# A change to a kernel

A Trainium2 kernel in raw Bass. Each change is traced through the code before it is run; then its result is given, and at the end why.

## The inputs

From the reference program:

~~~python
D_MODEL = 1024
BATCH = 1
SEQ = 512
DEPTH = 2
CHUNK = 64
Q_BLOCK = 128
EPS = 1e-6
GLA_HEADS = 4
GLA_DK = 64
GLA_DV = 128
GLA_RANK = 16
GLA_TAU = 16.0
DSA_HEADS = 4
DSA_HD = 128
IDX_HEADS = 8
IDX_HD = 64
TOPK_MAX = 256
DIFF_HEADS = 4
DIFF_HD = 64
BR_W = 512
N_BRANCH = 3
SIZES = [
    GLA_HEADS * GLA_DK, GLA_HEADS * GLA_DK, GLA_HEADS * GLA_DV, GLA_RANK, BR_W,
    DSA_HEADS * DSA_HD, DSA_HEADS * DSA_HD, DSA_HEADS * DSA_HD,
    IDX_HEADS * IDX_HD, IDX_HD, IDX_HEADS, BR_W,
    DIFF_HEADS * 2 * DIFF_HD, DIFF_HEADS * 2 * DIFF_HD, DIFF_HEADS * 2 * DIFF_HD, BR_W,
    N_BRANCH * D_MODEL,
]
N_IN = int(sum(SIZES))
SPLIT_AT = [int(s) for s in np.cumsum(SIZES)[:-1]]
F32 = jnp.float32
MIX_WIDTH = D_MODEL
POOL_WIDTH = D_MODEL // 2
POOL_WINDOWS = (2, 4, 8, 16)
POOL_GROUPS = len(POOL_WINDOWS)
POOL_GC = POOL_WIDTH // POOL_GROUPS
HEAD_DIM = 64
NSA_HEADS = (MIX_WIDTH - POOL_WIDTH) // HEAD_DIM
KV_GROUPS = 2
CMP_LEN = 32
CMP_STRIDE = 16
def setup_inputs(seed=0):
    out = dict(first_inputs(seed))
    for name, value in second_inputs(seed + 1).items():
        if name != "x":
            out[name + "_2"] = value
    return out
def setup_inputs(seed=0):
    import zlib
    import numpy as np
    out = dict(_drawn_inputs(seed))
    spreads = {}
    factors = {'gla_norm_g': 5.658,
     'dsa_qn_g': 8.0,
     'dsa_kn_g': 8.0,
     'diff_qn_g': 6.488,
     'diff_kn_g': 6.386,
     'diff_lq1': 3.253,
     'diff_lk1': 4.669,
     'b_mod_2': 3.077,
     'norm1_2': 7.665,
     'q_norm_2': 8.0,
     'k_norm_2': 8.0}
    for name, (base, spread) in spreads.items():
        noise = np.random.default_rng([zlib.crc32(name.encode()), seed]).standard_normal(out[name].shape)
        drawn = base * np.exp(spread * noise) if base else spread * noise
        out[name] = __import__('jax').numpy.asarray(drawn.astype(out[name].dtype))
    for name, factor in factors.items():
        out[name] = (out[name] * factor).astype(out[name].dtype)
    return out
~~~

## The kernel

This version passes the check below. Parts that the changes do not touch are left out, as marked.

~~~python
import numpy as np
from contextlib import ExitStack
import concourse.bass as bass
from concourse import mybir
ALU = mybir.AluOpType
ACT = mybir.ActivationFunctionType
F32 = mybir.dt.float32
F32R = mybir.dt.float32r
BF16 = mybir.dt.bfloat16
I32 = mybir.dt.int32
AX = mybir.AxisListType.X
P = 128
DEPTH = 2
T = 512
TILES = T // P
D = 1024
KC = D // P
CHUNK = 64
EPS = 1e-6
NEG = -(2.0 ** 100)
TAKEN = -3.0e38
UNSEEN = -1.0e38
C_GQ, C_GK, C_GV, C_GA, C_GZ = 0, 256, 512, 1024, 1040
C_BQ, C_BK, C_BV, C_IQ, C_IK, C_IW, C_BZ = 1552, 2064, 2576, 3088, 3600, 3664, 3672
C_CQ, C_CK, C_CV, C_CZ, C_GATE = 4184, 4696, 5208, 5720, 6232
GLA_RANK, GLA_DK, GLA_TAU, IDX_HEADS, TOPK = 16, 64, 16.0, 8, 128
E_U, E_Q, E_K, E_V = 0, 512, 1024, 1408
N_V = 408
N_CMP, CMP_LEN, CMP_STRIDE = 31, 32, 16
FF_GROUPS = 8
RING, SPLIT = 6, 5
MODS = 2
WIDTH = [P * (t + 1) for t in range(TILES)]
AT = [sum(WIDTH[:t]) for t in range(TILES)]
MANY = [2, 2, 1, 1]
QUADS = [(t, j, p) for t in range(TILES) for j in range(2) for p in range(0, 4, MANY[t])]
SCRATCH = 4
MOD_STEPS = 48
MOD_FIRST = 61
COLS = {}
def _cols():
    n = 0
    for l in range(DEPTH):
        for name, k in (("norm_g", 8), ("dsa_q", 1), ("dsa_k", 1), ("diff_q", 1), ("diff_k", 1),
                        ("norm1", 8), ("norm2", 8), ("pool_scale", 4)):
            COLS[name, l] = n
            n += k
    return n
N_COLS = _cols()
def unit(name, l, block, col, n, slices, rows=D, w="w_in", row0=0, act="h"):
    quarters, chunks = (1, KC) if name == "small" else (rows // 256, 2)
    return dict(name=name, l=l, block=block, col=col, n=n, slices=slices, quarters=quarters, chunks=chunks,
                w=w, row0=row0, act=act)
def tok(n=512, c0=0):
    return [("tok", t, c0, n) for t in range(TILES)]
def feat(blocks=4, c0=0):
    return [("feat", b, c0 + b * P, P) for b in range(blocks)]
def halves():
    return [(f"feat{half}", b, b * P, P) for half in range(2) for b in range(4)]
FIRST = """
# ... lines 61 to 114 left out
SECOND = """
# ... lines 116 to 145 left out
def steps(order, l, named):
    out = []
    for word in order.split():
        kind, *rest = word.rstrip("/").split(".")
        rest = [int(x) if x.isdigit() else x for x in rest]
        if kind in named:
            out.append(("front" if word.endswith("/") else "sweep", named[kind], *rest))
        elif kind == "evac":
            out.append((kind, named[rest[0]], *rest[1:]))
        else:
            out.append((kind, l, *rest))
    return out
def make_timeline(blocks=(1, 2), layers=DEPTH):
    line, units = [], []
    named = {}
    def sweeps(u):
        units.append(u)
        i = len(units) - 1
        named[u["name"]] = i
        return [("sweep", i, p, q) for p in range(len(u["slices"]) // 2) for q in range(u["quarters"])]
    def norm_head(stage, first, then=[]):
        two = lambda kind, pair: [(kind, stage, 2 * pair), (kind, stage, 2 * pair + 1)]
        stats = lambda pair: two("stats", pair) + [("scale", stage, pair)]
        last = line[-4:]
        if last and all(x[0] == "sweep" for x in last):
            del line[-4:]
            line.extend(stats(0) + last[0:3] + two("turn", 0) + last[3:4] + stats(1))
            line.extend(first[0:3] + two("turn", 1) + first[3:4] + then + first[4:])
        else:
            line.extend(stats(0) + [("columns",)] + two("stats", 1) + two("turn", 0) + [("scale", stage, 1)])
            line.extend(first[0:2] + two("turn", 1) + first[2:4] + [("constants",)] + then + first[4:])
    if 1 in blocks:
        for l in range(layers):
            U = lambda name, col, n, slices, **k: sweeps(unit(name, l, 1, col, n, slices, **k))
# ... lines 180 to 189 left out
            def branch(b):
                for c in range(2):
                    U(f"gate{b}{c}", C_GATE + b * D + c * 512, 512, tok())
                    U(f"br{b}{c}", c * 512, 512, tok(), rows=512, w=f"w_br{b}", act="y")
# ... lines 194 to 203 left out
    if 2 in blocks:
        for l in range(layers):
            U = lambda name, col, n, slices, **k: sweeps(unit(name, l, 2, col, n, slices, **k))
# ... lines 207 to 229 left out
        for n, step in enumerate(line):
# ... lines 231 to 236 left out
        after = {}
# ... lines 238 to 243 left out
        for n, step in enumerate([None] + old):
# ... lines 245 to 248 left out
    for step in line:
# ... lines 250 to 260 left out
MOVED = {"act": """prob_turn.b.0.0>logit_exp.b.0.2 cq.1.1>prob_turn.b.1.1 decay3.2>decay3.3 mix0.0.2>mix0.0.1
# ... lines 262 to 268 left out
def orders(line, units):
    own = {"pe": line}
    for engine, moved in MOVED.items():
        own[engine] = seq = list(line)
        for l in sorted({u["l"] for u in units}):
            named = {u["name"]: i for i, u in enumerate(units) if u["l"] == l}
            for pair in moved.split():
                step, place = (steps(word, l, named)[0] for word in pair.split(">"))
                seq.remove(step)
                seq.insert(seq.index(place) + 1, step)
    return own
class Ledger:
    def __init__(self, known=None):
        self.count, self.events, self.known = {}, {}, known
        self.sems, self.banks, self.last = {}, {}, {}
    def mark(self, sem, *keys, by=1):
        self.sems[sem.name] = sem
        self.count[sem.name] = self.count.get(sem.name, 0) + by
        for key in keys:
            self.note(key, sem)
        return by
    def note(self, key, sem):
        assert key not in self.events, key
        self.events[key] = (sem.name, self.count[sem.name])
    def now(self, sem):
        return self.count[sem.name]
    def at(self, *key):
        if self.known is None:
            return 1
        return self.known.events[key if len(key) > 1 else key[0]][1]
    def place(self, *key):
        if self.known is None:
            return self.any, 1
        name, value = self.known.events[key if len(key) > 1 else key[0]]
        return self.by_name[name], value
ROOTS = 7
BANK_RINGS = {"proj": ((0,), (1,), (2,), (3,)), "aux": ((4,), (5,), (6,)), "out": ((7,),),
              "logit": ((0, 1), (2, 3)), "logit0": ((2, 3),), "low": ((0,), (1,)), "pair": ((4, 5),), "aux6": ((6,),),
              "logit_b": ((4,), (5,)), "logit_c": ((4, 5),), "turn": ((4,), (5,), (6,), (7,))}
def build(nc, a, out, known=None, blocks=(1, 2), layers=DEPTH):
# ... lines 309 to 315 left out
    G = len(stream)
    last_use, unread, first = {}, {}, 0
    for k, step in enumerate(line):
        if step[0] == "sweep":
            last_use[start[step[1]] + step[3]] = k
    for k, step in enumerate(line):
# ... lines 322 to 325 left out
    L = Ledger(known)
    bank_of = known.banks if known else L.banks
    scr_slot, scr_prev, n, holder = {}, {}, 0, {}
    for step in line:
# ... lines 330 to 340 left out
        elif step[0] in ("k_rot", "q_rot", "cmp_key"):
# ... lines 342 to 349 left out
    def y_free(step):
        _, l, m, t = step
        if m == "c":
            return [("turned", ("key_turn", l, "ck", TILES - 1))]
        prev = scr_prev["scr", step]
        return [] if prev is None else [("free", prev)]
    def y_at(l, m, t):
        return ybuf[:, t] if m == "c" else scr[:, scr_slot["scr", ("y_tok", l, m, t)]]
    with ExitStack() as ctx:
        def sb(name, shape, dt=F32):
            return ctx.enter_context(nc.sbuf_tensor(name, shape, dt))
        def semaphore(name):
            return ctx.enter_context(nc.semaphore(name))
        product, act_high, act_result = semaphore("product"), semaphore("act_high"), semaphore("act_result")
        dve_result, pool_low = semaphore("dve_result"), semaphore("pool_low")
        const_loaded, x_loaded, old_x_loaded = semaphore("const_loaded"), semaphore("x_loaded"), semaphore("old_x_loaded")
        first_x_loaded = semaphore("first_x_loaded")
        late_loaded = semaphore("late_loaded")
        vec_loaded, cmp_loaded, rates_loaded = semaphore("vec_loaded"), semaphore("cmp_loaded"), semaphore("rates_loaded")
        mod_loaded, raw_loaded = [semaphore(f"mod_loaded{i}") for i in range(MODS)], [semaphore(f"raw_loaded{i}") for i in range(RING)]
        cmp_w_loaded = semaphore("cmp_w_loaded")
        x_saved, stored = semaphore("x_saved"), semaphore("stored")
        L.any = product
        L.by_name = {sem.name: sem for sem in (product, act_high, act_result, dve_result, pool_low, x_loaded, first_x_loaded, *raw_loaded)}
        mark, note, at, place, now = L.mark, L.note, L.at, L.place, L.now
        xm = sb("xm", [P, TILES, D])
        hTh, hTl = sb("hTh", [P, KC, T], F32R), sb("hTl", [P, KC, T], F32R)
        with nc.sbuf_tensor("yarena", [P, 16 * 256], F32) as yarena:
            pass
        yTh, yTl = sb("yTh", [P, 4, T], F32R), sb("yTl", [P, 4, T], F32R)
        with nc.sbuf_tensor("raw", [P, RING, 2, 512], F32) as raw:
# ... lines 381 to 391 left out
        with nc.sbuf_tensor("arena", [P, 64 * 256], F32) as arena:
# ... lines 393 to 397 left out
        with nc.sbuf_tensor("bands", [P, 640], F32) as bands:
# ... lines 399 to 404 left out
        stat = sb("stat", [P, 8, 32])
        nsm = sb("nsm", [P, 4, 32])
# ... lines 407 to 410 left out
        ps = ctx.enter_context(nc.psum_tensor("ps", [P, 8, 512], F32))
# ... lines 412 to 416 left out
        def region(kb, *shape, of=None):
            n = int(np.prod(shape))
            v = (arena if of is None else of)[:, kb * 256:kb * 256 + n]
            names = "abcd"[:len(shape)]
            if len(shape) > 1:
                v = v.rearrange(f"p ({' '.join(names)}) -> p {' '.join(names)}",
                                **{m: s for m, s in zip(names[1:], shape[1:])})
            return v
# ... lines 425 to 428 left out
        PR = {"b": region(48, 2, 1, 512), "c": region(16, 2, 2, 512)}
        PT = {"b": region(40, 4, 512), "c": region(24, 4, 512)}
# ... lines 431 to 441 left out
        S = region(40, 2, 8, 128)
# ... lines 443 to 446 left out
        kT4, cT, cd, ktk = region(0, 4, T), region(8, 4, T), region(16, 4, 512), region(24, 4, 384)
        rot, qtk, qT8 = region(30, 4, 128), region(32, 4, 512), region(40, 4, T)
        cw, cX = region(0, 2, 16, 64, of=yarena), region(8, 2, 16, 2, 31, of=yarena)
        w2s = region(61, 2, 64)[0:64]
        utk, vt = region(48, 4, 512), region(56, 4, 256)
        V4, cS, PTc = region(60, 2, 64), region(62, 256), tokr[:, :, :].rearrange("p g (n q) -> p g n q", n=4)
        grow, poolw = region(8, D), region(12, 4, P)
        small4 = region(14, 512)
        silk, silv, kcT = small4[:, 0:64], small4[:, 64:320], small4[:, 320:384]
        PP, PP0 = region(32, 2, 2, 512), region(24, 2, 2, 256)
        PPT = [region(0, 4, 2, 4, P, of=yarena), region(16, 4, 2, 4, P)]
        ffacc, grow2 = region(0, TILES, D, of=arena2), region(16, D, of=arena2)
        hgain = glag[:, :, :].rearrange("p l (j n) -> p (l j) n", j=2)
        F = [(yTh, yTl), (f2h, f2l)]
        SS = {"ek": 4, "eq": 5, "bq": 0, "bk": 1, "cq": 2, "ck": 3}
        def q_scale(m, t, h):
            n = parts[m] * (4 * t + h)
            return stat[:, SS[m + "q"], n:n + parts[m]]
        def ppt_free(l, t, j):
            return ("value2", l, t - 1, j) if t else ("turned", ("cmp_turn", l, TILES - 1)) if j else ("hidden", l, 1)
        def prob_of(t, n):
            return (PP if t else PP0)[:, n % 2]
        def ppt_copy(t, j, p, b0):
            if MANY[t] == 2:
                return (PPT[j][:, 0:t + 1, p // 2].rearrange("p c h q -> p c (h q)"), ps[:, b0:b0 + t + 1])
            dst = PPT[j][:, 0:t + 1, p // 2, 2 * (p % 2):2 * (p % 2) + 2].rearrange("p c o q -> p o c q")
            return dst, ps[:, b0:b0 + 2, 0:WIDTH[t]].rearrange("p o (c q) -> p o c q", q=P)
        def piece(buffer, slot, u):
            v = buffer[:, slot].rearrange("p c n -> p (c n)")
            return v.rearrange("p (c n) -> p c n", c=u["chunks"])[:, :, 0:u["n"]]
        def col(name, l, k=0, n=1):
            c = COLS[name, l] + k
            return colT[:, c:c + n]
        def y_parts(step):
            _, l, m, t = step
            y = y_at(l, m, t)
            if m != "a":
                return [(y, ps[:, bank_of.get(("value", l, m, t), 0)], z_[m][:, t])]
            heads = lambda v, odd: v.rearrange("p (n o d) -> p n o d", n=2, o=2)[:, :, odd]
            return [(heads(y, odd), ps[:, bank_of.get((("gla_out", l, t), odd), 0), 0:256].rearrange("p (n d) -> p n d", n=2),
                     heads(z_[m][:, t], odd)) for odd in range(2)]
# ... lines 488 to 494 left out
        def _(sp):
# ... lines 496 to 525 left out
            def load_mod(m):
                l, k = m // MOD_STEPS, m % MOD_STEPS
                if m == 1:
                    sp.wait_ge(dve_result, at("c_act"))
                if m >= MODS:
                    sp.wait_ge(dve_result, at("mod", m - MODS))
                sp.dma_start(modw[:, m % MODS], a["w_mod_2"][l, P * k:P * k + P, :])\
                    .then_inc(mod_loaded[m % MODS], mark(mod_loaded[m % MODS], ("modw", m), by=16))
# ... lines 534 to 536 left out
            for step in line:
# ... lines 538 to 566 left out
                elif step[0] == "layer":
# ... lines 568 to 571 left out
                    elif 1 in blocks:
                        sp.wait_ge(product, at("merged_turned", layers - 1, 0))
                    vl = lambda dst, src: sp.dma_start(dst, src).then_inc(vec_loaded, mark(vec_loaded, by=16))
                    vl(rot, a["rot"].rearrange("(t p) n -> p t n", p=P))
                    if l == 0:
# ... lines 577 to 629 left out
        def _(pe):
            turn = {}
            def bank(ring, key):
                n = turn.get(ring, 0)
                turn[ring] = n + 1
                b = BANK_RINGS[ring][n % len(BANK_RINGS[ring])]
                for x in b:
                    if x in L.last:
                        pe.wait_ge(*place("free", L.last[x]))
                    L.last[x] = key
                L.banks[key] = b[0]
                return ps[:, b[0]:b[0] + 2] if len(b) == 2 else ps[:, b[0]]
            def turn4(dst, src, n=4):
                for c in range(n):
                    last = pe.transpose(dst[:, c * P:(c + 1) * P], src[:, c * P:(c + 1) * P], ident)
                return last
# ... lines 646 to 703 left out
            for step in own["pe"]:
# ... lines 705 to 799 left out
                elif kind == "logits":
                    _, l, m, t, h = step
                    W = WIDTH[t]
# ... lines 803 to 842 left out
                elif kind == "q_rope":
                    _, l, t = step
                    b = bank("aux", step)
                    pe.wait_ge(dve_result, at("roped_q", l, t))
                    turn4(b, tokr[:, t % 2]).then_inc(product, mark(product, ("turned", step)))
                elif kind == "cmp_turn":
# ... lines 849 to 885 left out
                elif kind == "pool_band":
                    _, l, g = step
                    b = bank("aux6", step)
                    pe.wait_ge(vec_loaded, at("rope_loaded", l))
                    for t in range(TILES):
                        pe.wait_ge(act_result, at("utk", l, t))
# ... lines 892 to 928 left out
                elif kind == "pair_logits":
                    _, l, t, j, p = step
                    W = WIDTH[t]
# ... lines 932 to 965 left out
                        last = pe.transpose(b[:, 0, g * P:(g + 1) * P], cS[:, g * P:(g + 1) * P], ident)
                    last.then_inc(product, mark(product, ("turned", step)))
                elif kind == "pair_value":
                    _, l, t, j = step
                    if j == 0:
                        if t == 0:
                            pe.wait_ge(dve_result, at("rooted", l, "eq", 1))
                            pe.wait_ge(dve_result, at("rooted", l, "cmp"))
                        bank("out", ("o", l, t))
                    b = ps[:, L.banks["o", l, t]]
                    if j == 0:
                        pe.wait_ge(act_result, at("PTc", l, t))
                        pe.wait_ge(act_result, at("V4", l))
# ... lines 979 to 998 left out
        def _(act):
            def high(g):
                u = stream[g][0]
                act.wait_ge(*place("raw", g))
                if g >= SPLIT:
                    act.wait_ge(product, at("used", g - SPLIT))
                act.activation(piece(wh, g % SPLIT, u), piece(raw, g % RING, u), ACT.Copy)\
                    .then_inc(act_high, mark(act_high, ("high", g)))
            made, seen_sweep = [0], [next(x for x in line if x[0] == "sweep")]
            def scratch(key):
                if scr_prev[key] is not None:
                    act.wait_ge(*place("free", scr_prev[key]))
                return scr[:, scr_slot[key]]
# ... lines 1012 to 1088 left out
            for step in own["act"]:
# ... lines 1090 to 1106 left out
                elif kind == "stats":
# ... lines 1108 to 1114 left out
                    squared = scr[:, 2 * (t % 2):2 * (t % 2) + 2].rearrange("p a n -> p (a n)") if opening else xn[:, t % 2]
                    act.activation(squared, xm[:, t], ACT.Square, accum_out=stat[:, 7, t:t + 1])\
                        .then_inc(act_result, mark(act_result, ("ss", stage, t)))
                    if opening and t % 2 == 1:
# ... lines 1119 to 1123 left out
                elif kind == "scale":
                    _, stage, pair = step
                    act.wait_ge(dve_result, at("root", step))
                    act.activation(xn[:, 0], xm[:, 2 * pair], ACT.Copy, scale=nsm[:, 3, 0:1])\
                        .then_inc(act_result, mark(act_result, ("xn", stage, 2 * pair)))
                elif kind == "turn":
                    _, stage, t = step
                    for hb in range(2 * (t % 2)):
                        for t2 in (t - 1, t):
                            st = ("turn", stage, t2)
                            act.wait_ge(dve_result, at("h32", st, hb))
                            act.activation(hTh[:, 4 * hb:4 * hb + 4, t2 * P:(t2 + 1) * P],
                                           ps[:, bank_of.get((st, hb), 0)].rearrange("p (c n) -> p c n", c=4), ACT.Copy)\
                                .then_inc(act_result, mark(act_result, ("hh", st, hb)))
                elif kind in ("q_turn", "key_turn"):
                    _, l, m, t = step
                    m = m[0]
                    r = "q" if kind == "q_turn" else "k"
                    dst = (qT if r == "q" else kT)[m][:, :, t * P:(t + 1) * P]
                    name = {"b": "dsa_", "c": "diff_"}[m] + r
                    act.wait_ge(product, at("turned", step))
# ... lines 1145 to 1275 left out
                elif kind == "pair_exp":
# ... lines 1277 to 1284 left out
                    elif n in (4, 5):
                        act.wait_ge(dve_result, at("roped_q", l, TILES - 1))
                    else:
                        act.wait_ge(product, at("prob_turned", l, n - 2))
# ... lines 1289 to 1324 left out
        def _(dve):
            def rsqrt(y, v, room=None, *keys):
                m, n = v.shape[0], v.shape[-1]
                half, tmp, root = nsm[0:m, 2, 0:n], nsm[0:m, 3, 0:n], y if room is None else room[:, 0:n]
                dve.tensor_scalar(root.bitcast(I32), v.bitcast(I32), -0.5, float(0x5f3759df), ALU.mult, ALU.add)\
                    .then_inc(dve_result, mark(dve_result))
                dve.wait_ge(dve_result, now(dve_result))
                dve.tensor_scalar(half, v, -0.5, None, ALU.mult).then_inc(dve_result, mark(dve_result))
                dve.wait_ge(dve_result, now(dve_result))
                for r in range(3):
                    dve.tensor_tensor(tmp, root, half, ALU.mult).then_inc(dve_result, mark(dve_result))
                    dve.wait_ge(dve_result, now(dve_result))
                    dve.tensor_tensor(tmp, tmp, root, ALU.mult).then_inc(dve_result, mark(dve_result))
                    dve.wait_ge(dve_result, now(dve_result))
                    dve.scalar_tensor_tensor(y if r == 2 else root, tmp, 1.5, root, ALU.add, ALU.mult)\
                        .then_inc(dve_result, mark(dve_result, *(keys if r == 2 else ())))
                    dve.wait_ge(dve_result, now(dve_result))
            def evacuate(i, s):
# ... lines 1343 to 1349 left out
                    if s == 0:
                        dve.memset(gaT[64:96, :], 1.0).then_inc(dve_result, mark(dve_result, ("ones_row", l)))
                    dve.wait_ge(act_result, at("small", l, s))
                    dve.tensor_copy(ikT[64:128, 256 * s:256 * s + 256], b[0:64, 0:256])\
                        .then_inc(dve_result, mark(dve_result, ("keys", l, s), free))
                elif name in ("ek", "eq"):
                    nh, c = (4, 0) if name == "ek" else (8, 16)
                    dve.wait_ge(act_result, at("sq", i, s))
                    dve.wait_ge(dve_result, at("h", ("a", l), TILES - 1, 1))
                    dve.tensor_reduce(ps[:, ROOTS, c + idx * nh:c + (idx + 1) * nh],
                                      scr[:, scr_slot[key], 0:64 * nh].rearrange("p (h d) -> p h d", h=nh), AX, ALU.add)\
                        .then_inc(dve_result, mark(dve_result, ("sumsq", l, name, idx), ("free", key)))
                elif name == "ev":
                    dve.wait_ge(act_result, at("gates_tanh", l, idx))
                    dve.tensor_scalar(gts[:, idx], gts[:, idx], 1.0, 0.5, ALU.add, ALU.mult)\
                        .then_inc(dve_result, mark(dve_result, ("gates", l, idx)))
# ... lines 1366 to 1379 left out
                elif name[:2] == "fu":
                    g = int(name[2])
                    t0, n = (0, T) if mode == "feat" else (256 * int(mode[4]), 256)
                    tmp, b = scr[:, scr_slot[key], 0:n], b[:, 0:n]
                    dve.wait_ge(product, at("product", i, s))
                    if scr_prev[key] is not None:
                        dve.wait_ge(*place("free", scr_prev[key]))
                    dve.tensor_scalar(tmp, b, 0.0, None, ALU.max).then_inc(dve_result, mark(dve_result))
                    dve.wait_ge(dve_result, now(dve_result))
                    dve.tensor_tensor(b, b, tmp, ALU.mult).then_inc(dve_result, mark(dve_result, ("relu2", i, s), ("free", key)))
                    dve.wait_ge(dve_result, now(dve_result))
                    dve.wait_ge(act_result, at("fh", i, s))
# ... lines 1392 to 1447 left out
                    dst = xm[:, idx, c * 512:(c + 1) * 512]
                    dve.wait_ge(product, at("product", i, s))
                    dve.wait_ge(old_x_loaded, at("old_x", l, idx))
                    stage = ("n", l + 1) if l + 1 < layers else ("a", 0) if 2 in blocks else "end"
                    fin = [("x", stage, idx)] if c == 1 else []
                    dve.tensor_tensor(dst, b, dst, ALU.add).then_inc(dve_result, mark(dve_result, free, *fin))
            def rotate(x, tmp, table, nh, rows=P):
                for half in range(2):
                    sine = table[:, 64 + 32 * half:96 + 32 * half].unsqueeze(1).to_broadcast([rows, nh, 32])
                    dve.tensor_tensor(tmp[:, :, 32 * half:32 * half + 32], x[:, :, 32 - 32 * half:64 - 32 * half],
                                      sine, ALU.mult).then_inc(dve_result, mark(dve_result))
                    dve.wait_ge(dve_result, now(dve_result))
                dve.tensor_tensor(x, x, table[:, 0:64].unsqueeze(1).to_broadcast([rows, nh, 64]), ALU.mult)\
                    .then_inc(dve_result, mark(dve_result))
                dve.wait_ge(dve_result, now(dve_result))
            for step in own["dve"]:
# ... lines 1464 to 1536 left out
                elif kind == "turn":
# ... lines 1538 to 1540 left out
                    for hb in range(2):
                        pair = []
                        for t2 in (t - 1, t):
# ... lines 1544 to 1547 left out
                            if stage[0] == "n":
                                g = col("norm_g", stage[1], 4 * hb, 4).unsqueeze(2).to_broadcast([P, 4, P])
                                dve.tensor_tensor(v, v, g, ALU.mult).then_inc(dve_result, mark(dve_result, ("h32", st, hb)))
                            else:
                                lo = (0 if stage[0] == "a" else 24) + 4 * hb
                                g = gain[:, 0 if stage[0] == "a" else 1, 4 * hb:4 * hb + 4].unsqueeze(2).to_broadcast([P, 4, P])
                                shift = modT[:, stage[1], lo:lo + 4].unsqueeze(2).to_broadcast([P, 4, P])
                                dve.tensor_tensor(v, v, g, ALU.mult).then_inc(dve_result, mark(dve_result))
                                dve.wait_ge(dve_result, now(dve_result))
# ... lines 1557 to 1563 left out
                elif kind == "rstd":
                    l, name = step[1:3]
                    nh = 4 if name[0] == "b" else 8
                    s = stat[:, SS[name], 0:4 * nh]
                    v = nsm[:, 0, 0:4 * nh]
                    if name[0] == "e":
                        nh, half = {"ek": 8, "eq": 16}[name], step[3]
                        s, c = stat[:, SS[name], nh * half:nh * half + nh], {"ek": 0, "eq": 16}[name] + nh * half
                        v = ps[:, ROOTS, c:c + nh]
                        dve.wait_ge(dve_result, at("sumsq", l, name, 2 * half + 1))
                        dve.tensor_scalar(v, v, 1.0 / 64, EPS, ALU.mult, ALU.add).then_inc(dve_result, mark(dve_result))
                        dve.wait_ge(dve_result, now(dve_result))
                        rsqrt(s, v, ps[:, ROOTS, 64:112], ("rooted", l, name, half))
                        continue
                    dve.wait_ge(dve_result, at("sumsq", l, name, TILES - 1))
                    dve.tensor_scalar(v, s, nh / 512.0, EPS, ALU.mult, ALU.add).then_inc(dve_result, mark(dve_result))
                    dve.wait_ge(dve_result, now(dve_result))
                    if name[1] == "q":
                        rsqrt(nsm[:, 1, 0:4 * nh], v)
                        dve.tensor_scalar(s, nsm[:, 1, 0:4 * nh], float(nh / 512.0) ** 0.5, None, ALU.mult)\
                            .then_inc(dve_result, mark(dve_result, ("rstd", l, name)))
                        dve.wait_ge(dve_result, now(dve_result))
                    else:
                        rsqrt(s, v)
                elif kind == "key_turn":
                    _, l, name, t = step
                    nh = 4 if name[0] == "b" else 8
                    dve.wait_ge(act_result, at("ktok", l, name[0], t))
                    kv = ktok[:, t].rearrange("p (h d) -> p h d", h=nh)
                    r = stat[:, SS[name], t * nh:(t + 1) * nh].unsqueeze(2).to_broadcast([P, nh, 512 // nh])
                    dve.tensor_tensor(kv, kv, r, ALU.mult).then_inc(dve_result, mark(dve_result, ("scaled_key", l, name, t)))
                elif kind == "index":
                    _, l, t, h = step
                    key = step
                    W = WIDTH[t]
# ... lines 1599 to 1750 left out
                elif kind == "gains":
# ... lines 1752 to 1754 left out
                    dve.wait_ge(dve_result, now(dve_result))
                    for j, (name, lo) in enumerate((("norm1", 8), ("norm2", 32))):
                        dve.scalar_tensor_tensor(gain[:, j], modT[:, l, lo:lo + 8], 1.0, col(name, l, 0, 8),
                                                 ALU.add, ALU.mult).then_inc(dve_result, mark(dve_result))
                        dve.wait_ge(dve_result, now(dve_result))
                elif kind in ("k_rot", "q_rot"):
                    _, l, t = step
                    key = ("scr", step)
                    name, nh = ("ek", 4) if kind == "k_rot" else ("eq", 8)
                    x = (ktk if name == "ek" else qtk)[:, t, 0:64 * nh]
                    x3 = x.rearrange("p (h d) -> p h d", h=nh)
                    dve.wait_ge(*place(("ktk", l, t) if name == "ek" else ("qtk", l, t)))
                    dve.wait_ge(vec_loaded, at("rope_loaded", l))
                    r = stat[:, SS[name], t * nh:(t + 1) * nh].unsqueeze(2).to_broadcast([P, nh, 64])
                    dve.tensor_tensor(x3, x3, r, ALU.mult).then_inc(dve_result, mark(dve_result))
                    dve.wait_ge(dve_result, now(dve_result))
                    if name == "eq":
                        dve.scalar_tensor_tensor(x3, x3, 0.125, hgain[:, 0].unsqueeze(1).to_broadcast([P, 8, 64]), ALU.mult, ALU.mult)\
                            .then_inc(dve_result, mark(dve_result))
                        dve.wait_ge(dve_result, now(dve_result))
                    else:
                        x4 = x.rearrange("p (b g d) -> p b g d", b=2, g=2)
                        g = hgain[:, 1:3].unsqueeze(2).to_broadcast([P, 2, 2, 64])
                        dve.tensor_tensor(x4, x4, g, ALU.mult).then_inc(dve_result, mark(dve_result))
                        dve.wait_ge(dve_result, now(dve_result))
                    if scr_prev[key] is not None:
                        dve.wait_ge(*place("free", scr_prev[key]))
                    tmp = scr[:, scr_slot[key], 0:64 * nh].rearrange("p (h d) -> p h d", h=nh)
                    rotate(x3, tmp, rot[:, t], nh)
                    prev = ("turned", (kind[0] + "_rope", l, t - 2)) if t >= 2 else ("turned", ("k_rope", l, t + 2)) if name == "eq" else \
                        ("value2", l - 1, TILES - 1, 0) if l > 0 else None
                    if prev:
                        dve.wait_ge(*place(prev))
                    if name == "eq":
                        dve.tensor_tensor(tokr[:, t % 2].rearrange("p (h d) -> p h d", h=8), x3, tmp, ALU.add)\
                            .then_inc(dve_result, mark(dve_result, ("roped_q", l, t), ("free", key)))
                        dve.wait_ge(dve_result, now(dve_result))
                    else:
                        for half in range(2):
                            dst = tokr[:, t % 2].rearrange("p (h r d) -> p h r d", h=4, r=2)[:, :, half]
                            dve.tensor_tensor(dst, x3, tmp, ALU.add)\
                                .then_inc(dve_result, mark(dve_result, *([("roped_k", l, t), ("free", key)] if half else [])))
                            dve.wait_ge(dve_result, now(dve_result))
                elif kind == "cmp_in":
# ... lines 1799 to 1802 left out
                    for g in range(2):
                        pe_ = peT[:, j:j + 16].unsqueeze(2).to_broadcast([P, 16, 31])
                        dve.tensor_tensor(cX[:, kv, :, g], src[:, :, g], pe_, ALU.add)\
                            .then_inc(dve_result, mark(dve_result, *([("cX", l, kv)] if g else [])))
# ... lines 1807 to 1810 left out
                elif kind == "cmp_hidden":
# ... lines 1812 to 1814 left out
                    for g in range(2):
# ... lines 1816 to 1821 left out
                        else:
                            dst = silv[0:64, P * g:P * g + P].rearrange("p (r n) -> p r n", r=4)[:, :, 0:31]
                            dve.scalar_tensor_tensor(dst, th.unsqueeze(1).to_broadcast([64, 4, 31]), 1.0,
                                                     hid.unsqueeze(1).to_broadcast([64, 4, 31]), ALU.add, ALU.mult)\
                                .then_inc(dve_result, mark(dve_result, *keys))
                            dve.wait_ge(dve_result, now(dve_result))
                elif kind == "cmp_key":
                    _, l = step
                    key = ("scr", step)
                    dve.wait_ge(act_result, at("kc_raw", l))
                    dve.wait_ge(vec_loaded, at("rope_loaded", l))
                    if scr_prev[key] is not None:
                        dve.wait_ge(*place("free", scr_prev[key]))
                    x3 = kcd[0:32, 0:128].rearrange("p (g d) -> p g d", g=2)
                    tmp = scr[0:32, scr_slot[key], 0:128].rearrange("p (g d) -> p g d", g=2)
                    dve.tensor_tensor(tmp, x3, x3, ALU.mult).then_inc(dve_result, mark(dve_result))
                    dve.wait_ge(dve_result, now(dve_result))
                    v, r = ps[0:32, ROOTS, 48:50], nsm[0:32, 1, 0:2]
                    dve.tensor_reduce(v, tmp, AX, ALU.add).then_inc(dve_result, mark(dve_result))
                    dve.wait_ge(dve_result, now(dve_result))
                    dve.tensor_scalar(v, v, 1.0 / 64, EPS, ALU.mult, ALU.add).then_inc(dve_result, mark(dve_result))
                    dve.wait_ge(dve_result, now(dve_result))
                    rsqrt(r, v, ps[0:32, ROOTS, 50:56], ("rooted", l, "cmp"))
                    dve.tensor_tensor(x3, x3, r.unsqueeze(2).to_broadcast([32, 2, 64]), ALU.mult)\
                        .then_inc(dve_result, mark(dve_result))
                    dve.wait_ge(dve_result, now(dve_result))
                    dve.tensor_tensor(x3, x3, hgain[0:32, 3].unsqueeze(1).to_broadcast([32, 2, 64]), ALU.mult)\
                        .then_inc(dve_result, mark(dve_result))
                    dve.wait_ge(dve_result, now(dve_result))
                    rotate(x3, tmp, cmprot[0:32], 2, 32)
                    dve.tensor_tensor(tmp, x3, tmp, ALU.add).then_inc(dve_result, mark(dve_result, ("free", key)))
                    dve.wait_ge(dve_result, now(dve_result))
                    for half in range(2):
                        dst = kcd[0:32, :].rearrange("p (g r d) -> p g r d", g=2, r=2)[:, :, half]
                        dve.tensor_copy(dst, tmp)\
                            .then_inc(dve_result, mark(dve_result, *([("kc_roped", l)] if half else [])))
                        dve.wait_ge(dve_result, now(dve_result))
                elif kind == "pool":
# ... lines 1860 to 1946 left out
INPUTS = ["x", "w_in", "w_br", "w_out", "c_2", "w_mod_2",
# ... lines 1948 to 1955 left out
    def rotation(pos):
        inv = np.float32(10000.0) ** (-np.arange(32, dtype=np.float32) * np.float32(2.0) / np.float32(64))
        ang = pos.astype(np.float32)[:, None] * inv[None, :].astype(np.float32)
        c, s = np.cos(ang), np.sin(ang)
        return np.concatenate([c, c, -s, s], axis=1).astype(np.float32)
# ... lines 1961 to 1992 left out
def program(draft, nc, arrays, result, **options):
    def tensors(nc):
        a = {n: nc.dram_tensor(f"in_{n}_dram", x.shape, mybir.dt.from_np(x.dtype), kind="ExternalInput").ap()
             for n, x in arrays.items()}
        a["x_kept"] = nc.dram_tensor("x_kept", (DEPTH, TILES, P, D), F32, kind="Internal").ap()
        return a, nc.dram_tensor("out_0_dram", result, F32, kind="ExternalOutput").ap()
    known = build(draft, *tensors(draft), **options)
    build(nc, *tensors(nc), known=known, **options)
def kernel(**inputs):
    import concourse.bacc as bacc
    from concourse.bass_utils import run_bass_kernel_spmd
    nc, draft = (bacc.Bacc("TRN2", target_bir_lowering=False, num_devices=1) for _ in range(2))
    arrays = {n: np.ascontiguousarray(inputs[n]) for n in INPUTS} | constants()
    arrays["rate_rows"] = np.concatenate([np.zeros((DEPTH, 8, 256), np.float32), inputs["gla_wa2"], inputs["gla_ba"][:, None]], 1)
    arrays["w_mod_2"] = np.ascontiguousarray(inputs["w_mod_2"].transpose(0, 2, 1))
    arrays |= vectors(inputs)
    program(draft, nc, arrays, arrays["x"].shape)
    r = run_bass_kernel_spmd(nc, [{f"in_{n}_dram": x for n, x in arrays.items()}], core_ids=[0])
    return r.results[0]["out_0_dram"]
~~~

## The check

Each version is built for the chip and then run in the instruction-level simulator with its race detector on. The run must end, and the outputs must be finite and agree with the reference within bounds. A version can fail by a data race, a semaphore race, a deadlock, NaN or inf, wrong values, a read of memory that it has not written, or a refusal by the build. The simulator fills memory that was never written with NaN and refuses most reads of bytes that still belong to an earlier tile.

## Change 1, to the kernel above

~~~diff
--- before.py
+++ after.py
@@ -456,6 +456,7 @@
         PP, PP0 = region(32, 2, 2, 512), region(24, 2, 2, 256)
         PPT = [region(0, 4, 2, 4, P, of=yarena), region(16, 4, 2, 4, P)]
         ffacc, grow2 = region(0, TILES, D, of=arena2), region(16, D, of=arena2)
+        ropes, gains3 = ps[:, ROOTS, 64:320], ps[:, ROOTS, 320:512]
         hgain = glag[:, :, :].rearrange("p l (j n) -> p (l j) n", j=2)
         F = [(yTh, yTl), (f2h, f2l)]
         SS = {"ek": 4, "eq": 5, "bq": 0, "bk": 1, "cq": 2, "ck": 3}
@@ -969,7 +970,7 @@
                     _, l, t, j = step
                     if j == 0:
                         if t == 0:
-                            pe.wait_ge(dve_result, at("rooted", l, "eq", 1))
+                            pe.wait_ge(dve_result, at("roped_q", l, TILES - 1))
                             pe.wait_ge(dve_result, at("rooted", l, "cmp"))
                         bank("out", ("o", l, t))
                     b = ps[:, L.banks["o", l, t]]
@@ -1135,6 +1136,14 @@
                             act.activation(hTh[:, 4 * hb:4 * hb + 4, t2 * P:(t2 + 1) * P],
                                            ps[:, bank_of.get((st, hb), 0)].rearrange("p (c n) -> p c n", c=4), ACT.Copy)\
                                 .then_inc(act_result, mark(act_result, ("hh", st, hb)))
+                elif kind == "layer":
+                    l = step[1]
+                    act.wait_ge(dve_result, at("h", ("a", l), TILES - 1, 1))
+                    act.wait_ge(vec_loaded, at("rope_loaded", l))
+                    act.activation(ropes.rearrange("p (t a n) -> p t a n", t=TILES, a=2),
+                                   rot.rearrange("p t (a n) -> p t a n", n=32)[:, :, 0:4:3], ACT.Copy)
+                    act.activation(gains3, hgain[:, 0:3].rearrange("p j n -> p (j n)"), ACT.Copy)\
+                        .then_inc(act_result, mark(act_result, ("rope_tables", l)))
                 elif kind in ("q_turn", "key_turn"):
                     _, l, m, t = step
                     m = m[0]
@@ -1353,10 +1362,9 @@
                     dve.tensor_copy(ikT[64:128, 256 * s:256 * s + 256], b[0:64, 0:256])\
                         .then_inc(dve_result, mark(dve_result, ("keys", l, s), free))
                 elif name in ("ek", "eq"):
-                    nh, c = (4, 0) if name == "ek" else (8, 16)
+                    nh = 4 if name == "ek" else 8
                     dve.wait_ge(act_result, at("sq", i, s))
-                    dve.wait_ge(dve_result, at("h", ("a", l), TILES - 1, 1))
-                    dve.tensor_reduce(ps[:, ROOTS, c + idx * nh:c + (idx + 1) * nh],
+                    dve.tensor_reduce(stat[:, SS[name], idx * nh:(idx + 1) * nh],
                                       scr[:, scr_slot[key], 0:64 * nh].rearrange("p (h d) -> p h d", h=nh), AX, ALU.add)\
                         .then_inc(dve_result, mark(dve_result, ("sumsq", l, name, idx), ("free", key)))
                 elif name == "ev":
@@ -1451,6 +1459,17 @@
                     stage = ("n", l + 1) if l + 1 < layers else ("a", 0) if 2 in blocks else "end"
                     fin = [("x", stage, idx)] if c == 1 else []
                     dve.tensor_tensor(dst, b, dst, ALU.add).then_inc(dve_result, mark(dve_result, free, *fin))
+            def rotate_by_sums(x, tmp, t, nh):
+                turns = ropes.rearrange("p (t a n) -> p t a n", t=TILES, a=2)[:, t]
+                for half, sign in enumerate((-1.0, 1.0)):
+                    sine = turns[:, 1].unsqueeze(1).to_broadcast([P, nh, 32])
+                    dve.scalar_tensor_tensor(tmp[:, :, 32 * half:32 * half + 32], x[:, :, 32 - 32 * half:64 - 32 * half], sign,
+                                             sine, ALU.mult, ALU.mult).then_inc(dve_result, mark(dve_result))
+                    dve.wait_ge(dve_result, now(dve_result))
+                x4 = x.rearrange("p h (a n) -> p (h a) n", a=2)
+                dve.tensor_tensor(x4, x4, turns[:, 0].unsqueeze(1).to_broadcast([P, 2 * nh, 32]), ALU.mult)\
+                    .then_inc(dve_result, mark(dve_result))
+                dve.wait_ge(dve_result, now(dve_result))
             def rotate(x, tmp, table, nh, rows=P):
                 for half in range(2):
                     sine = table[:, 64 + 32 * half:96 + 32 * half].unsqueeze(1).to_broadcast([rows, nh, 32])
@@ -1568,12 +1587,14 @@
                     v = nsm[:, 0, 0:4 * nh]
                     if name[0] == "e":
                         nh, half = {"ek": 8, "eq": 16}[name], step[3]
-                        s, c = stat[:, SS[name], nh * half:nh * half + nh], {"ek": 0, "eq": 16}[name] + nh * half
+                        c = {"ek": 0, "eq": 16}[name] + nh * half
                         v = ps[:, ROOTS, c:c + nh]
                         dve.wait_ge(dve_result, at("sumsq", l, name, 2 * half + 1))
-                        dve.tensor_scalar(v, v, 1.0 / 64, EPS, ALU.mult, ALU.add).then_inc(dve_result, mark(dve_result))
-                        dve.wait_ge(dve_result, now(dve_result))
-                        rsqrt(s, v, ps[:, ROOTS, 64:112], ("rooted", l, name, half))
+                        dve.wait_ge(act_result, at("rope_tables", l))
+                        s = stat[:, SS[name], nh * half:nh * half + nh]
+                        dve.tensor_scalar(v, s, 1.0 / 64, EPS, ALU.mult, ALU.add).then_inc(dve_result, mark(dve_result))
+                        dve.wait_ge(dve_result, now(dve_result))
+                        rsqrt(v, v, ps[:, ROOTS, 48:64])
                         continue
                     dve.wait_ge(dve_result, at("sumsq", l, name, TILES - 1))
                     dve.tensor_scalar(v, s, nh / 512.0, EPS, ALU.mult, ALU.add).then_inc(dve_result, mark(dve_result))
@@ -1764,23 +1785,24 @@
                     x = (ktk if name == "ek" else qtk)[:, t, 0:64 * nh]
                     x3 = x.rearrange("p (h d) -> p h d", h=nh)
                     dve.wait_ge(*place(("ktk", l, t) if name == "ek" else ("qtk", l, t)))
-                    dve.wait_ge(vec_loaded, at("rope_loaded", l))
-                    r = stat[:, SS[name], t * nh:(t + 1) * nh].unsqueeze(2).to_broadcast([P, nh, 64])
+                    dve.wait_ge(act_result, at("rope_tables", l))
+                    c = {"ek": 0, "eq": 16}[name] + t * nh
+                    r = ps[:, ROOTS, c:c + nh].unsqueeze(2).to_broadcast([P, nh, 64])
                     dve.tensor_tensor(x3, x3, r, ALU.mult).then_inc(dve_result, mark(dve_result))
                     dve.wait_ge(dve_result, now(dve_result))
                     if name == "eq":
-                        dve.scalar_tensor_tensor(x3, x3, 0.125, hgain[:, 0].unsqueeze(1).to_broadcast([P, 8, 64]), ALU.mult, ALU.mult)\
+                        dve.scalar_tensor_tensor(x3, x3, 0.125, gains3[:, 0:64].unsqueeze(1).to_broadcast([P, 8, 64]), ALU.mult, ALU.mult)\
                             .then_inc(dve_result, mark(dve_result))
                         dve.wait_ge(dve_result, now(dve_result))
                     else:
                         x4 = x.rearrange("p (b g d) -> p b g d", b=2, g=2)
-                        g = hgain[:, 1:3].unsqueeze(2).to_broadcast([P, 2, 2, 64])
+                        g = gains3[:, 64:192].rearrange("p (b d) -> p b d", b=2).unsqueeze(2).to_broadcast([P, 2, 2, 64])
                         dve.tensor_tensor(x4, x4, g, ALU.mult).then_inc(dve_result, mark(dve_result))
                         dve.wait_ge(dve_result, now(dve_result))
                     if scr_prev[key] is not None:
                         dve.wait_ge(*place("free", scr_prev[key]))
                     tmp = scr[:, scr_slot[key], 0:64 * nh].rearrange("p (h d) -> p h d", h=nh)
-                    rotate(x3, tmp, rot[:, t], nh)
+                    rotate_by_sums(x3, tmp, t, nh)
                     prev = ("turned", (kind[0] + "_rope", l, t - 2)) if t >= 2 else ("turned", ("k_rope", l, t + 2)) if name == "eq" else \
                         ("value2", l - 1, TILES - 1, 0) if l > 0 else None
                     if prev:
@@ -1836,12 +1858,12 @@
                     tmp = scr[0:32, scr_slot[key], 0:128].rearrange("p (g d) -> p g d", g=2)
                     dve.tensor_tensor(tmp, x3, x3, ALU.mult).then_inc(dve_result, mark(dve_result))
                     dve.wait_ge(dve_result, now(dve_result))
-                    v, r = ps[0:32, ROOTS, 48:50], nsm[0:32, 1, 0:2]
+                    v, r = ps[0:32, ROOTS, 0:2], nsm[0:32, 1, 0:2]
                     dve.tensor_reduce(v, tmp, AX, ALU.add).then_inc(dve_result, mark(dve_result))
                     dve.wait_ge(dve_result, now(dve_result))
                     dve.tensor_scalar(v, v, 1.0 / 64, EPS, ALU.mult, ALU.add).then_inc(dve_result, mark(dve_result))
                     dve.wait_ge(dve_result, now(dve_result))
-                    rsqrt(r, v, ps[0:32, ROOTS, 50:56], ("rooted", l, "cmp"))
+                    rsqrt(r, v, ps[0:32, ROOTS, 2:4], ("rooted", l, "cmp"))
                     dve.tensor_tensor(x3, x3, r.unsqueeze(2).to_broadcast([32, 2, 64]), ALU.mult)\
                         .then_inc(dve_result, mark(dve_result))
                     dve.wait_ge(dve_result, now(dve_result))
~~~

### Trace

1. The diff, in its order.
   - Two new views of PSUM bank 7 (`ROOTS`): `ropes` on columns 64:320 and `gains3` on 320:512.
   - PE `pair_value` t=0 waits on `roped_q` of the last tile instead of `("rooted", l, "eq", 1)`.
   - ACT gains a `layer` branch: two waits and two copies from `rot` and `hgain` into bank 7, with event `rope_tables`.
   - The `ek`/`eq` sums go to `stat` rows 4 and 5, and the `h` wait is dropped.
   - `rotate_by_sums` is new.
   - `rstd` reads `stat`, leaves its roots in bank 7 columns 0:48, and uses 48:64 as room.
   - `k_rot`/`q_rot` read roots, gains and tables from PSUM.
   - `cmp_key` moves from columns 48:56 to 0:4.

2. Bank 7 columns. `ek` has nh=8 per half: 0:8 and 8:16. `eq` has nh=16 per half: 16:32 and 32:48. The room is `ps[:, ROOTS, 48:64]` and `rsqrt` takes `room[:, 0:n]` with n at most 16, so it ends at 64. `ropes` is 4·2·32 = 256 columns, 64 to 320. `gains3` is 3·64 = 192 columns, 320 to 512. The total is exactly 512 fp32, one 2 KiB bank. Only `cmp_key` overlaps anything; see step 8.

3. Table contents. `rotation` gives `[c, c, -s, s]`. With n=32, `[:, :, 0:4:3]` picks a=0 (c) and a=3 (+s). The old rotate used columns 64:96 (-s) for half 0 and 96:128 (+s) for half 1. The new one multiplies `x[:, :, 32:64]` by -1.0 and s for half 0, and `x[:, :, 0:32]` by 1.0 and s for half 1. The products are the same. The cosine step sees `x` as `[P, 2*nh, 32]`; h has step 64 and a has step 32, so they merge, and c is broadcast over both halves, which are equal in the table. For gains, `hgain[:, 0]` is `gains3[:, 0:64]`, and `hgain[:, 1:3]` is 64:192 viewed as (2, 64). Both match.

4. Are the operands legal? The Trainium skill's PSUM page allows a VectorE instruction at most one tensor input from PSUM.
   - `tensor_tensor(x3, x3, r)`: x3 is in `ktk`/`qtk` (SBUF), r in PSUM. One.
   - The gain multiplies and the `turns` multiplies: one each.
   - `rsqrt(v, v, room)`: the seed reads v only; `half` reads v only and lands in `nsm`; `tmp = root*half` has root in PSUM and half in SBUF; `tmp*root` has one; the last `scalar_tensor_tensor(y, tmp, 1.5, root)` has one.
   ACT writes fp32, which that page permits. Its output has three free dims (4, 2, 32) and its input has steps 128, 96, 1. No illegal operand appears.

5. Does `rsqrt(v, v, ...)` destroy its own input? The seed writes room and `half` is computed into `nsm[:, 2]` before the loop. v is written only at `y if r == 2 else root`, after its last read. Every instruction is followed by a wait on `now(dve_result)`. The roots are then in the columns that `k_rot` reads: `c = 0 + 4t` reaches 16 at t=3, and for eq `16 + 8t` reaches 48. The two halves cover tiles 0, 1 and 2, 3 as before.

6. Sums in `stat`. For `ek`, `idx*4` ends at 16; for `eq`, `idx*8` ends at 32; row width is 32. `rstd` half 0 of `ek` reads 0:8 after `sumsq` of idx 1; half 1 reads 8:16 after idx 3. All are DVE accesses with waits on `dve_result`. Rows 0 to 3 and 7 belong to others in the printed lines. The removed `h` wait protected bank 7 only, and the reduction no longer touches bank 7.

7. Who holds bank 7 when ACT writes it? The "turn" ring includes bank 7. `act.wait_ge(dve_result, at("h", ("a", l), TILES - 1, 1))` is the same event that used to admit DVE to the bank. ACT's own `hh` reads precede that event. DVE touches bank 7 next in `rstd`, behind `rope_tables`. Only the second ACT copy carries an increment. ScalarE's queue is strict FIFO per the Trainium skill's PSUM page, and the increment of the second copy stands behind the first. `k_rot` waits on the same event. No DVE access overlaps the ACT writes.
   Can that wait hang ACT? It would if `("layer", l)` stood before ACT's `turn` steps of tile 3, because `h` needs `hh` from ACT. `norm_head` inserts `then` after `two("turn", 1)` and `first[3:4]`, a place that fits `layer`, but the caller is left out. SP's `layer` branch waits `merged_turned` and loads block-2 data, so the step belongs to block 2 and ("a", l) exists. The position stays unproven.
   `rope_loaded` is on `vec_loaded`. DVE used it for both `rot` and `hgain`, so it covers both sources. The loads' own waits are partly left out.

8. Does `cmp_key` at 0:4 destroy key roots still to be read? It writes partitions 0:32, columns 0:4, which are the `ek` roots of tile 0. They are read only by `k_rot` t=0. `cmp_key` waits for `kc_raw`, later than cX, `cmp_hidden` and ACT work. Its room 2:4 fits n=2, and the sum in 0:2 is read before anything else writes there. If `cmp_key` came before `k_rot` 0 on DVE, the values would be wrong; if between `rstd` and later k tiles, only tile 0 matters. `cmp_key` stands behind a long chain, while `k_rot` 0 follows the first `rstd` half. The next key roots in overlapping columns would be the next layer's, and its `rstd` rewrites them. The order string is left out, so this rests on the chain and is not proved. ACT wrote bank 7 before `kc_raw` in its own order if `layer` stands early, so no collision arises here.

9. PE taking bank 7. `bank("out", ("o", l, 0))` now follows `roped_q` of tile 3 and `("rooted", l, "cmp")`. All eq reads of bank 7 precede `roped_q` 3. The k reads precede too: `q_rot` with t<2 waits `("turned", ("k_rope", l, t + 2))`. `cmp_key` touches bank 7 last in its `rsqrt`, marked by "rooted"; the lines after it use r in `nsm`. So the bank has no DVE reader when PE writes.
   Could the later wait close a cycle? `q_rot` 3 needs PE's `q_rope` 1, and `pair_value` t=0 now needs `q_rot` 3. `pair_value` already waits `PTc(l, 0)`, and `PTc` is a view over all of `tokr`. `q_rot` 3 writes `tokr[:, 1]` with no wait on PTc readers, so PTc must be written after `q_rope` 3 has consumed it in a passing kernel. Hence `roped_q` 3 already precedes `pair_value` t=0. No cycle.

10. Is `rot` overwritten before ACT reads it? `rot` is region 30:32, and `PPT[1]` is region 16:32. The read has moved earlier, and anything filling `PPT[1]` depends on rotated keys or queries, hence on `rope_tables`. The next layer's reload was already after the old, later DVE reads. The dropped DVE `rope_loaded` wait in `k_rot` is carried by ACT's wait.

11. The "rooted" event for ek/eq is no longer marked. Its only printed user was the PE wait, now changed; `rooted, cmp` is kept. The changed `rsqrt` call passes no keys, and `mark(dve_result)` accepts that. In the draft build `at` returns 1; in the second, `rope_tables`, `roped_q` and `h` are all noted.

12. Weighing. No certain fault is found. The remaining possibilities are a `layer` step placed before the last turns (deadlock) and `cmp_key` before `k_rot` 0 (wrong values); both rest on left-out order. The riskiest new access is ACT's write into bank 7, closed by the wait on `("h", ("a", l), TILES - 1, 1)` before it and by `at("rope_tables", l)` in `rstd` after it. The forecast is a pass.

Verdict before the run: it passes the check (chance of passing: 79 in 100).

### Result

The version passed the check. It also gave the right result on a Trainium2 chip.

## Why change 1 passed

A near version failed with a data race:

~~~text
PsumBankConflict: PSUM bank conflict (core 0): DVE WRITE(ps) and the earlier Activation WRITE(ps) both use PSUM bank 7, partitions 0-31, and nothing orders them: the earlier instruction is Activation instruction #787 and engine DVE is only synchronized with Activation instructions through #782.
Prior Instruction I-21447 : ACT Activation out=[dt.float32@ps_set+3904:[[4096, 128], [1, 192]]] in=[dt.float32@glag_set:[[256, 128], [1, 192]], 0, 1, 0] func=ActivationFunctionType.Copy  update:S[act_result]++1
[cut]
~~~

From that version to this one:

~~~diff
--- before.py
+++ after.py
@@ -1363,8 +1363,7 @@
                         .then_inc(dve_result, mark(dve_result, ("keys", l, s), free))
                 elif name in ("ek", "eq"):
-                    nh, c = (4, 0) if name == "ek" else (8, 16)
+                    nh = 4 if name == "ek" else 8
                     dve.wait_ge(act_result, at("sq", i, s))
-                    dve.wait_ge(dve_result, at("h", ("a", l), TILES - 1, 1))
-                    dve.tensor_reduce(ps[:, ROOTS, c + idx * nh:c + (idx + 1) * nh],
+                    dve.tensor_reduce(stat[:, SS[name], idx * nh:(idx + 1) * nh],
                                       scr[:, scr_slot[key], 0:64 * nh].rearrange("p (h d) -> p h d", h=nh), AX, ALU.add)\
                         .then_inc(dve_result, mark(dve_result, ("sumsq", l, name, idx), ("free", key)))
@@ -1592,5 +1591,7 @@
                         v = ps[:, ROOTS, c:c + nh]
                         dve.wait_ge(dve_result, at("sumsq", l, name, 2 * half + 1))
-                        dve.tensor_scalar(v, v, 1.0 / 64, EPS, ALU.mult, ALU.add).then_inc(dve_result, mark(dve_result))
+                        dve.wait_ge(act_result, at("rope_tables", l))
+                        s = stat[:, SS[name], nh * half:nh * half + nh]
+                        dve.tensor_scalar(v, s, 1.0 / 64, EPS, ALU.mult, ALU.add).then_inc(dve_result, mark(dve_result))
                         dve.wait_ge(dve_result, now(dve_result))
                         rsqrt(v, v, ps[:, ROOTS, 48:64])
~~~

The riskiest spot is bank 7, which ACT now fills with the rope tables and gains while DVE keeps its roots there.

The near version still ran `dve.tensor_reduce(ps[:, ROOTS, ...` in the `ek`/`eq` evacuation. It waited for `("h", ("a", l), TILES - 1, 1)`, a DVE event that admits ACT and DVE alike to the bank and says nothing of ACT's copies. The message names ACT #787 writing at element 3904 = 7·512 + 320, 192 wide: the `gains3` copy. DVE was synchronized only through #782. The DVE write is not named; likely it is that reduction, because the near version's `rstd`, which also lacked the `rope_tables` wait, runs after it.

Here the sums go to `stat[:, SS[name], ...]` in SBUF. DVE's first printed `ek`/`eq` write to bank 7 after the tables is the `tensor_scalar` in `rstd`, behind `dve.wait_ge(act_result, at("rope_tables", l))`. The increment for that event sits on #787's counterpart, the second copy, and the first copy precedes it in ScalarE's strict FIFO. ACT itself waits for the `h` event before writing.

The deciding rule is in the skill's PSUM page and in the message: two engines on one bank and quadrant must be ordered, even at disjoint columns.

The trace in hindsight. The forecast was right. Step 7 decided it: the `h` wait before ACT's copies and `rope_tables` before `rstd`. Step 6 saw the sums leave bank 7 but did not say that leaving them there would have raced with ACT's copies. 

The result settles two open doubts: the left-out place of `layer` does not hang ACT (step 7), and `cmp_key` at columns 0:4 does not spoil the tile 0 key roots (step 8). Both rested on left-out order. Step 9's claim that `PTc` follows `q_rope` 3, and step 10's on what fills `PPT[1]`, also leaned on unprinted lines. The `PTc` claim was drawn from the earlier kernel passing.

To carry over. When another engine starts filling free columns of a PSUM bank, check that every later access by the first engine to that bank and quadrant, at any column, is ordered behind the filler's last write or moves out of the bank, and that the filler is ordered behind the first engine's earlier accesses.
